# A change to a kernel

A Trainium2 kernel in raw Bass. Each change is traced through the code before it is run; then its result is given, and at the end why.

## The inputs

From the reference program:

~~~python
D_MODEL = 1024
BATCH = 1
SEQ = 256
DEPTH = 2
GRID_W = 64
CTX_LEN = 256
W_CONV = D_MODEL
W_LRU = D_MODEL
W_EVEN = W_CONV + W_LRU
N_LRU_HEADS = 8
LRU_HEAD_DIM = W_LRU // N_LRU_HEADS
CONV_WIDTH = 31
CONV_PAD = (15, 15)
SHORT_CONV_WIDTH = 4
SHORT_CONV_PAD = (2, 1)
LRU_C = 8.0
W_POOL = 2 * D_MODEL
POOL_WINDOWS = (2, 4, 8, 16)
N_POOL_GROUPS = len(POOL_WINDOWS)
POOL_GROUP_DIM = W_POOL // N_POOL_GROUPS
N_EVEN = (DEPTH + 1) // 2
N_ODD = DEPTH // 2
RMS_EPS = 1e-6
LN_EPS = 1e-5
DEPTH_2 = 1
A_HEADS = 4
A_DK = 128
A_DV = 128
A_KW = A_HEADS * A_DK
A_VW = A_HEADS * A_DV
A_CHUNK = 64
B_GROUPS = 4
B_GW = 128
B_W = B_GROUPS * B_GW
B_CHUNK = 2 * GRID_W
D_FF = -(-8 * D_MODEL // (3 * 256)) * 256
N_MOD = 6
EPS = 1e-6
CTX_STATE_COLS = 2 * A_KW + A_VW
IN_COLS = 3 * A_KW + 2 * A_VW + 2 * B_W + 2 * D_MODEL
_drawn_inputs = setup_inputs
def setup_inputs(seed=0):
    out = dict(first_inputs(seed))
    for name, value in second_inputs(seed + 1).items():
        if name != "x":
            out[name + "_2"] = value
    return out
def setup_inputs(seed=0):
    import zlib
    import numpy as np
    out = dict(_drawn_inputs(seed))
    spreads = {}
    factors = {'ev_conv_b': 8.0,
     'ev_ln_g': 5.793,
     'ev_ln_b': 21.59,
     'ev_b_r': 40.606,
     'ev_b_i': 21.451,
     'od_scale': 3.235,
     'ctx_2': 7.93,
     'c_ctx_2': 8.0,
     'b_mod_2': 5.358,
     'g_norm_a_2': 5.222,
     'ln_v_g_2': 8.0,
     'ln_v_b_2': 60.59,
     'b_s_2': 4.482}
    for name, (base, spread) in spreads.items():
        noise = np.random.default_rng([zlib.crc32(name.encode()), seed]).standard_normal(out[name].shape)
        drawn = base * np.exp(spread * noise) if base else spread * noise
        out[name] = __import__('jax').numpy.asarray(drawn.astype(out[name].dtype))
    for name, factor in factors.items():
        out[name] = (out[name] * factor).astype(out[name].dtype)
    return out
~~~

## The kernel

This version passes the check below. Parts that the changes do not touch are left out, as marked.

~~~python
from contextlib import ExitStack
import numpy as np
import concourse.bass as bass
from concourse import mybir
F32 = mybir.dt.float32
F32R = mybir.dt.float32r
I32 = mybir.dt.int32
ALU = mybir.AluOpType
ACT = mybir.ActivationFunctionType
P = 128
D = 1024
T = 256
KT = D // P
RING = 6
BANKS = 4
EPS6, EPS5 = 1e-6, 1e-5
EPS = 1e-6
GRID_W = 64
CONV_TAPS = 31
CONV_LEFT = CONV_TAPS // 2
SCONV_TAPS = 4
SCONV_LEFT = 2
WINDOWS = (2, 4, 8, 16)
HEADS = 4
CHUNK = 64
CHUNKS = T // CHUNK
FF = 2816
FT = FF // P
CV = KT // 2
def tiles_in_order():
# ... lines 31 to 46 left out
    order += [("wo", t) for t in range(KT)]
    order += [(n, t) for t in range(FT) for n in ("ua", "ub")]
    order += [(n, t) for t in range(KT) for n in ("d0", "d1", "d2")]
    return order
ORDER = tiles_in_order()
TILE = {key: n for n, key in enumerate(ORDER)}
NTILES = len(ORDER)
def psum_groups():
    place, n = {}, 0
    for name, t in ORDER:
        if name == "gate":
            continue
        if name == "cv":
            group = ("conv", t // 4)
        elif name in ("oa", "ob"):
            group = ("oab", t)
        elif name in ("d0", "d1", "d2"):
            group = ("dn", t)
        else:
            group = (name, t)
        if group not in place:
            place[group] = (n % BANKS, n // BANKS)
            n += 1
        place[(name, t)] = place[group]
    return place
PLACE = psum_groups()
SPLIT_NAMES = ("xb", "ou", "og", "oa", "ob", "f", "i", "q", "u", "v", "o", "ga2", "gb2", "pa", "pb", "wo", "ua", "ub",
               "d0", "d1", "d2")
HALVED = [n for n, key in enumerate(ORDER) if key[0] in SPLIT_NAMES]
NTH = {n: i for i, n in enumerate(HALVED)}
HI_RING = 6
MOD_TILES = KT + 3 * KT + 6 * KT
MOD_SLOTS = 4
PARAMS = [
    ("norm_g", 16), ("mod_b", 48), ("ev_conv_w", 31 * 8), ("ev_conv_b", 8), ("ev_ln_g", 8), ("ev_ln_b", 8),
    ("ev_sconv_w", 32), ("ev_sconv_b", 8), ("ev_b_r", 16), ("ev_b_i", 16), ("ev_lam", 16), ("od_scale", 16),
    ("final_g", 8), ("b_mod_2", 48), ("g_mix_2", 8), ("g_ffn_2", 8), ("lb_gamma_2", 16), ("g_norm_a_2", 1),
    ("ln_v_g_2", 4), ("ln_v_b_2", 4), ("g_final_2", 8),
]
COL = {}
_n = 0
for _name, _cols in PARAMS:
    COL[_name] = _n
    _n += _cols
NCOLS = _n
CONSTS = [("ident", P), ("ones", T), ("restart_f", T), ("restart_b", T), ("inv_count", len(WINDOWS) * GRID_W)]
CON = {}
# ... lines 94 to 97 left out
NCONS = _n
class Steps:
    def __init__(self, eng, sem):
        self.eng, self.sem, self.n = eng, sem, 0
    def do(self, ins):
        ins.then_inc(self.sem, 1)
        self.n = self.n + 1
        return self.n
    def sync(self, n=None):
        self.eng.wait_ge(self.sem, self.n if n is None else n)
def build(nc, ins, out):
    with ExitStack() as ctx:
        base = nc.sbuf_base + (-nc.sbuf_base) % 32
        def at(name, kib, shape, dt=F32):
            return nc.alloc_sbuf_tensor_at(name, [P] + shape, dt, offset=base + int(kib * 1024))
        def sem(name):
            return ctx.enter_context(nc.semaphore(name))
# ... lines 115 to 119 left out
        gb2 = at("gb2", 68, [KT, T])
# ... lines 121 to 129 left out
        W = 94
        ident = con[:, CON["ident"]:CON["ident"] + P]
        ones = con[:, CON["ones"]:CON["ones"] + P]
        def col(name, n=0, k=1):
            return cols[:, COL[name] + n:COL[name] + n + k]
        used = [0]
        def columns(n):
            used[0] += n
            assert used[0] <= 448
            return small[:, used[0] - n:used[0]]
# ... lines 140 to 147 left out
        XW = T + SCONV_TAPS
        ga = at("ga", W, [KT, T])
        LB = 4
        PAIR_BUF = (0, 2, 0, 2)
        lr = at("lr", W + 16, [LB, 2, 2 * T])
        li = at("li", W + 32, [LB, 2, 2 * T])
        la = at("la", W + 48, [LB, 2, 2 * T])
        gb = at("gb", W + 64, [KT, T])
        stmp = at("stmp", W + 72, [4, 2, T])
        lnsq = at("lnsq", W + 72, [KT, T])
        xpad = at("xpad", W + 80, [KT, 2, XW])
        UW = T + CONV_TAPS + 1
        upad = at("upad", W + 96.25, [KT, UW])
        lnt = at("lnt", W + 96.25, [8, T])
        conv = at("conv", W + 105.25, [KT, T])
        sq1 = at("sq1", W, [KT, T])
        t1 = at("t1", W + 8, [KT, T])
        PW = GRID_W + 16
        ROWS = T // GRID_W
        opad = at("opad", W + 16, [16, ROWS, PW])
        og = at("og", W + 36, [16, T])
        d_in = at("d_in", W + 52, [16, T])
        win = [at("win0", W + 68, [16, PW]), at("win1", W + 73, [16, PW])]
        y_hi = at("y_hi", W + 78, [16, T], F32R)
        vr1 = at("vr1", W + 94, [T])
        h1_hi = at("h1_hi", W + 97.25, [KT, T], F32R)
        h1_lo = at("h1_lo", W + 105.25, [KT, T], F32R)
        y_lo = at("y_lo", W + 97.25, [16, T], F32R)
        yt = at("yt", W + 8, [4, 2, T])
        ctx2T = at("ctx2T", W, [KT, T])
        sqc = at("sqc", W + 16, [KT, T])
        sq2 = at("sq2", W + 24, [KT, T])
        vr = at("vr", W + 32, [4, T])
        t2 = at("t2", W + 68, [KT, T])
        h2o_hi = at("h2o_hi", W + 36, [KT, T], F32R)
        h2o_lo = at("h2o_lo", W + 44, [KT, T], F32R)
        h2c_hi = at("h2c_hi", W + 52, [KT, T], F32R)
        h2c_lo = at("h2c_lo", W + 60, [KT, T], F32R)
        Lg = at("Lg", W, [2, HEADS, 2, T])
        Kk = at("Kk", W + 16, [2, HEADS, 2, T])
        kdT = at("kdT", W + 32, [HEADS, 2, P])
        u2 = at("u2", W + 52, [HEADS, T])
        v2 = at("v2", W + 56, [HEADS, T])
        St = at("St", W + 60, [CHUNKS, HEADS, P])
        tq = at("tq", W + 68, [HEADS, T])
        qi = at("qi", W + 72, [HEADS, T])
        ki = at("ki", W + 76, [HEADS, T])
        V = at("V", W + 80, [HEADS, 2, T])
        q = at("q", W + 88, [HEADS, T])
        og2 = at("og2", W + 92, [HEADS, T])
        vtok = at("vtok", W + 96.25, [2, 2, HEADS, P])
        wsT = at("wsT", W + 104.25, [HEADS, P])
        bsr = at("bsr", W + 106.25, [HEADS * P])
        sc = at("sc", W + 108.25, [HEADS * 2, P])
        tri = at("tri", W + 112.25, [2, P], I32)
        vn = at("vn", W + 80, [HEADS, T])
        vsq = at("vsq", W + 84, [HEADS, T])
        ga2 = at("ga2", W, [KT, T])
        vt = at("vt", W + 16, [2, HEADS, P])
        ob = at("ob", W + 20, [HEADS, T])
        osq = at("osq", W + 68, [HEADS, T])
        ors = at("ors", W + 72, [HEADS, T])
# ... lines 210 to 222 left out
        ps = [ctx.enter_context(nc.psum_tensor(f"ps{j}", [P, 2 * T], F32)) for j in range(BANKS)]
        px = [ctx.enter_context(nc.psum_tensor(f"px{j}", [P, 2 * T], F32)) for j in range(4)]
        raw_in = [sem(f"raw_in{j}") for j in range(RING)]
        w_hi_ready, w_lo_ready = sem("w_hi_ready"), sem("w_lo_ready")
        tile_done = sem("tile_done")
        ps_free = [sem(f"ps_free{j}") for j in range(BANKS)]
        mod0_in = [sem(f"mod0_in{n}") for n in range(KT)]
        modw_in = [sem(f"modw_in{j}") for j in range(MOD_SLOTS)]
        modw_used = [sem(f"modw_used{j}") for j in range(MOD_SLOTS)]
        in_cc, in_con, in_x, in_ctx, in_crow = (sem(n) for n in ("in_cc", "in_con", "in_x", "in_ctx", "in_crow"))
        in_crow2 = sem("in_crow2")
        xn_ready = sem("xn_ready")
        modc_ready = sem("modc_ready")
        pre_ready = sem("pre_ready")
        act_hi = sem("act_hi")
        h0_hi = sem("h0_hi")
        y_rounded, y_ready, ff_ready = sem("y_rounded"), sem("y_ready"), sem("ff_ready")
        h0_ready = sem("h0_ready")
        h_ready = sem("h_ready")
        u_ready = sem("u_ready")
        cv_ready = sem("cv_ready")
        conv_done = sem("conv_done")
        ya_ready, yb_ready = sem("ya_ready"), sem("yb_ready")
        d_ready, oa_ready, ob_ready, m_ready = sem("d_ready"), sem("oa_ready"), sem("ob_ready"), sem("m_ready")
        cc_ready = sem("cc_ready")
        crow_ready = sem("crow_ready")
        sq_ready = sem("sq_ready")
        stat_done = sem("stat_done")
        var_ready = sem("var_ready")
        sd_ready = sem("sd_ready")
        mod0_rows = sem("mod0_rows")
        mod0_out = sem("mod0_out")
        mod0_done = sem("mod0_done")
        softplus_in = sem("softplus_in")
        softplus_ex = sem("softplus_ex")
        lru_cols = sem("lru_cols")
        gates_pe = sem("gates_pe")
        gates_out = sem("gates_out")
        exp_ready = sem("exp_ready")
# ... lines 262 to 295 left out
        def psum_of(name, t):
            return ps[PLACE[(name, t)][0]]
        def emptied(eng, name, t):
            bank, before = PLACE[(name, t)]
            eng.wait_ge(ps_free[bank], before + 1)
        def free_of(name, t):
            return ps_free[PLACE[(name, t)][0]]
        @block.sync
        def _(sp):
# ... lines 305 to 309 left out
            for k in range(KT):
                sp.dma_start(m0[:, k, :], ins["mod0_w"][k]).then_inc(mod0_in[k], 16)
            def weights(first, end):
                for n in range(first, end):
                    if n >= RING:
                        sp.wait_ge(tile_done, n - RING + 1)
                    sp.dma_start(raw[n % RING][:], ins["stream"][n]).then_inc(raw_in[n % RING], 16)
# ... lines 317 to 334 left out
        def _(pool):
            for t in range(MOD_TILES):
                j = t % MOD_SLOTS
                if t >= MOD_SLOTS:
                    pool.wait_ge(modw_used[j], t // MOD_SLOTS)
                elif t == 0:
                    pool.wait_ge(mod0_in[KT - 1], 16)
                pool.dma_start(modw[j][:], ins["mod_w"][t]).then_inc(modw_in[j], 16)
        @block.tensor
        def _(pe):
            def first_modulation():
                for k in range(KT):
                    pe.wait_ge(mod0_in[k], 16)
                    for n in range(4):
                        last = pe.matmul(ps[n][0:2, :], ccs[:, 2 * k:2 * k + 2], m0[:, k, n * 2 * T:(n + 1) * 2 * T],
                                         start=(k == 0), stop=(k == KT - 1))
                        if k == KT - 1:
                            last.then_inc(mod0_rows, 1)
                for n in range(2 * KT):
                    pe.wait_ge(mod0_out, n // 4 + 1)
                    last = pe.transpose(px[3][:, 2 * n:2 * n + 2], mrow[0:2, n * P:(n + 1) * P], ident[0:2, 0:2])
                last.then_inc(mod0_done, 1)
            def stats(bank, squares, ready, signal=sq_ready, tiles=KT):
                for k in range(tiles):
                    pe.wait_ge(signal, ready + k + 1)
                    last = pe.matmul(bank[:, 0:T], ones, squares(k), start=(k == 0),
                                     stop=(k == tiles - 1))
                last.then_inc(stat_done, 1)
            def weights(name, t):
                n = TILE[(name, t)]
                pe.wait_ge(raw_in[n % RING], 16 * (n // RING + 1))
                return raw[n % RING]
            def bank_of(name, t):
                bank, before = PLACE[(name, t)]
                if before:
                    pe.wait_ge(ps_free[bank], before)
                return ps[bank]
            def half(name, t, moving, width=T, ready=None, tiles=KT, first=True, last=True):
                w = weights(name, t)
                o = bank_of(name, t) if first else psum_of(name, t)
                for k in range(tiles):
                    if ready is not None:
                        pe.wait_ge(ready[0], ready[1] + k + 1)
                    mm = pe.matmul(o[:, 0:width], w[:, k, :], moving(k), start=(first and k == 0),
                                   stop=(last and k == tiles - 1))
                mm.then_inc(tile_done, 1)
            def split_weights(name, t):
                n = TILE[(name, t)]
                pe.wait_ge(w_lo_ready, NTH[n] + 1)
                return w_hi[NTH[n] % HI_RING], w_lo[n % RING]
            def three(o, wh, wl, hi, lo, start, stop):
                pe.matmul(o, wh, hi, start=start, stop=False)
                pe.matmul(o, wh, lo, start=False, stop=False)
                return pe.matmul(o, wl, hi, start=False, stop=stop)
            def thirds(name, t, hi, lo, width=T, ready=None, tiles=KT, first=True, last=True):
                wh, wl = split_weights(name, t)
                o = bank_of(name, t) if first else psum_of(name, t)
                for k in range(tiles):
                    if ready is not None:
                        pe.wait_ge(ready[0], ready[1] + k + 1)
                    mm = three(o[:, 0:width], wh[:, k, :], wl[:, k, :], hi(k), lo(k), first and k == 0,
                               last and k == tiles - 1)
                mm.then_inc(tile_done, 1)
            pe.wait_ge(in_con, 32)
            stats(px[0], lambda k: sq0[:, k, :], 0)
# ... lines 400 to 402 left out
            for t in range(KT):
                wh, wl = split_weights("xb", t)
                o = bank_of("xb", t)
                for k in range(KT):
# ... lines 407 to 410 left out
                    mm = three(o[:, :], wh[:, k, :], wl[:, k, :], h_hi[:, :, k, :], h_lo[:, :, k, :], k == 0, k == KT - 1)
                mm.then_inc(tile_done, 1)
            def own(k):
                return h[:, 1, k, :]
# ... lines 415 to 419 left out
            def gates(pair):
                w = weights("gate", pair)
                for e in range(2):
                    head = 2 * pair + e
                    for b in range(4):
                        if head:
                            pe.wait_ge(gates_out, 4 * (head - 1) + b + 1)
                        mm = pe.matmul(px[b][:, :], w[:, 4 * e + b, :], xpad[:, head, :, SCONV_LEFT:SCONV_LEFT + T],
                                       start=True, stop=True)
                        mm.then_inc(tile_done if e == 1 and b == 3 else gates_pe, 1)
            pe.wait_ge(u_ready, KT)
            gates(0)
            for t in range(3):
                half("gb", t, own)
            for c in range(CV):
                o = bank_of("cv", 4 * c)
                pe.wait_ge(cv_ready, c + 1)
                for part in range(4):
                    w = weights("cv", 4 * c + part)
                    taps = min(8, CONV_TAPS - 8 * part)
                    for k in range(taps):
                        n = 8 * part + k
                        mm = pe.matmul(o[:, 0:T], w[:, k, :], upad[:, CV + c, n:n + T], start=(n == 0),
                                       stop=(n == CONV_TAPS - 1))
                    mm.then_inc(tile_done, 1)
            pe.wait_ge(gates_out, 8)
            gates(1)
# ... lines 447 to 454 left out
            def ya(t, **more):
                half("ya", t, lambda k: conv[:, k, :], **more)
            ya(0, ready=(ya_ready, 0))
            ya(1)
            gates(3)
            for t in range(2, KT):
                ya(t)
            half("yb", 0, lambda k: gb[:, k, :], ready=(yb_ready, 0))
            for t in range(1, KT):
                half("yb", t, lambda k: gb[:, k, :])
            stats(px[0], lambda k: sq1[:, k, :], 2 * KT)
            h1 = (lambda k: h1_hi[:, k, :], lambda k: h1_lo[:, k, :])
            for t in range(2 * KT):
                thirds("ou", t, *h1, ready=(h_ready, 0) if t == 0 else None)
            for t in range(2 * KT):
                thirds("og", t, *h1)
            for t in range(KT):
                w, o = weights("grp", t), bank_of("grp", t)
                pe.wait_ge(d_ready, t // 2 + 1)
                for e in range(2):
                    for k in range(4):
                        mm = pe.matmul(o[:, e * T:(e + 1) * T], w[:, 4 * e + k, :], d_in[:, 4 * (t // 2) + k, :],
                                       start=(k == 0), stop=(k == 3))
                mm.then_inc(tile_done, 1)
            stats(px[1], lambda k: sqc[:, k, :], 3 * KT)
            for t0_ in range(0, KT, 4):
                for t in range(t0_, t0_ + 4):
                    thirds("oa", t, lambda k: y_hi[:, k, :], lambda k: y_lo[:, k, :], last=False,
                           ready=(y_ready, 0) if t == 0 else None)
                for t in range(t0_, t0_ + 4):
                    thirds("ob", t, lambda k: y_hi[:, KT + k, :], lambda k: y_lo[:, KT + k, :], first=False,
                           ready=(y_ready, KT) if t == 0 else None)
            both = ((h2o_hi, h2o_lo), (h2c_hi, h2c_lo))
            for s in (1, 0):
                hi, lo = both[s]
                for t in range(4):
                    wh, wl = split_weights("f", t)
                    o = bank_of("f", t) if s else psum_of("f", t)
                    for k in range(KT):
                        if t == 0:
                            pe.wait_ge(h_ready, (KT if s else 2 * KT) + k + 1)
                        mm = three(o[:, s * T:(s + 1) * T], wh[:, k, :], wl[:, k, :], hi[:, k, :], lo[:, k, :], k == 0,
                                   k == KT - 1)
                    if s == 0:
                        mm.then_inc(tile_done, 1)
                    elif t == 0:
                        stats(px[0], lambda k: sq2[:, k, :], 4 * KT)
                    elif t == 3:
                        stats(px[2], lambda k: sqc[:, k, :], 5 * KT)
            def both_tokens(name, t):
                wh, wl = split_weights(name, t)
                o = bank_of(name, t)
                for s in range(2):
                    hi, lo = both[s]
                    for k in range(KT):
                        mm = three(o[:, s * T:(s + 1) * T], wh[:, k, :], wl[:, k, :], hi[:, k, :], lo[:, k, :], k == 0,
                                   k == KT - 1)
                mm.then_inc(tile_done, 1)
            for t in range(4, 2 * HEADS):
                both_tokens("f", t)
            for t in range(HEADS):
                both_tokens("i", t)
            own2 = (lambda k: h2o_hi[:, k, :], lambda k: h2o_lo[:, k, :])
            thirds("q", 0, *own2)
            for s in range(2):
                for n in range(2):
                    for hd in range(HEADS):
                        if s == 0 and n == 0:
                            emptied(pe, "i", hd)
                        last = pe.transpose(px[2 * s + n][:, hd * P:(hd + 1) * P], V[:, hd, s, n * P:(n + 1) * P], ident)
                    last.then_inc(hg_pe, 1)
            for t in range(1, HEADS):
                thirds("q", t, *own2)
            def keys(d, s):
                for n in range(2):
                    pe.wait_ge(hg_act, 4 + 4 * d)
                    for hd in range(2):
                        for tile in range(2):
                            last = pe.transpose(px[n][:, (2 * hd + tile) * P:(2 * hd + tile + 1) * P],
                                                Kk[:, d, 2 * n + hd, s, tile * P:(tile + 1) * P], ident)
                    last.then_inc(hg_pe, 1)
            def context_state(d):
                pe.wait_ge(hg_act, 4 + 4 * d + 2)
                for hd in range(HEADS):
                    for tile in range(2):
                        last = pe.matmul(px[0][:, hd * P:(hd + 1) * P], kdT[:, hd, tile, :], vtok[:, 1, tile, hd, :],
                                         start=(tile == 0), stop=(tile == 1))
                last.then_inc(hg_pe, 1)
            def chunk_state(d, n):
                if n == 0:
                    pe.wait_ge(hg_act, 4 + 4 * d + 4)
                if n == 1:
                    pe.wait_ge(hg_dve, 9 * d + 6)
                c = (0, 1, 2)[n] if d == 0 else (3, 2, 1)[n]
                rows = slice((c % 2) * CHUNK, (c % 2 + 1) * CHUNK)
                for hd in range(HEADS):
                    last = pe.matmul(px[n % 2][:, hd * P:(hd + 1) * P], kdT[rows, hd, c // 2, :],
                                     vtok[rows, 0, c // 2, hd, :], start=True, stop=True)
                last.then_inc(hg_pe, 1)
            def scores(d):
                pe.wait_ge(hg_dve, 9 * d + 8)
                for hd in range(HEADS):
                    for tile in range(2):
                        t = slice(tile * P, (tile + 1) * P)
                        r = 2 * (hd % 2) + tile
                        last = pe.matmul(px[hd // 2][:, r * P:(r + 1) * P], ki[:, hd, t], qi[:, hd, t], start=True,
                                         stop=True)
                last.then_inc(hg_pe, 1)
# ... lines 563 to 643 left out
            for t in range(HEADS):
                for name, hi, lo, ready in (("pa", oa_hi, oa_lo, oa_ready), ("pb", ob_hi, ob_lo, ob_ready)):
# ... lines 646 to 648 left out
                    for e in range(2):
                        for k in range(4):
                            mm = three(o[:, e * T:(e + 1) * T], wh[:, 4 * e + k, :], wl[:, 4 * e + k, :], hi[:, k, :],
                                       lo[:, k, :], k == 0, k == 3)
                    mm.then_inc(tile_done, 1)
            wh, wl = split_weights("wo", 0)
            o = bank_of("wo", 0)
            for k in range(KT):
                pe.wait_ge(m_ready, k // 2 + 1)
                mm = three(o[:, 0:T], wh[:, k, :], wl[:, k, :], m_hi[:, k, :], m_lo[:, k, :], k == 0, k == KT - 1)
            mm.then_inc(tile_done, 1)
            for t in range(1, KT):
                thirds("wo", t, lambda k: m_hi[:, k, :], lambda k: m_lo[:, k, :])
# ... lines 662 to 673 left out
        def _(act):
            S = Steps(act, act_step)
            split = [0]
            def highs(name, t):
                while split[0] < len(HALVED) and HALVED[split[0]] <= TILE[(name, t)]:
                    n = HALVED[split[0]]
                    act.wait_ge(raw_in[n % RING], 16 * (n // RING + 1))
                    if split[0] >= HI_RING:
                        act.wait_ge(tile_done, HALVED[split[0] - HI_RING] + 1)
                    act.activation(w_hi[split[0] % HI_RING][:], raw[n % RING][:], ACT.Copy).then_inc(w_hi_ready, 1)
                    split[0] += 1
            def done(name, t):
                highs(*ORDER[min(TILE[(name, t)] + RING - 2, NTILES - 1)])
                act.wait_ge(tile_done, TILE[(name, t)] + 1)
# ... lines 688 to 701 left out
            for n in range(4):
                act.wait_ge(mod0_rows, n + 1)
                act.activation(mrow[0:2, n * 2 * T:(n + 1) * 2 * T], ps[n][0:2, :], ACT.Copy).then_inc(mod0_out, 1)
            highs("xb", 3)
            act.wait_ge(modc_ready, 1)
# ... lines 707 to 714 left out
            def shifted(count, dst, src, shift):
                for k in range(KT):
                    act.wait_ge(pre_ready, count + k + 1)
                    act.activation(dst[:, k, :], src[:, k, :], ACT.Identity, bias=shift[:, k:k + 1]).then_inc(act_hi, 1)
            for t in range(KT):
                done("xb", t)
                act.activation(xpad[:, t, :, SCONV_LEFT:SCONV_LEFT + T],
                               psum_of("xb", t)[:].rearrange("p (s t) -> p s t", s=2), ACT.Copy) \
                   .then_inc(free_of("xb", t), 1)
            for t in range(KT):
                done("va", t)
# ... lines 726 to 732 left out
            def gb_out(t):
                done("gb", t)
                act.activation(gb[:, t, :], psum_of("gb", t)[:, 0:T], ACT.Silu).then_inc(free_of("gb", t), 1)
            def sigmoids(p):
                if p >= 2:
                    act.wait_ge(lru_free, 2 * p - 2)
                for head in (2 * p, 2 * p + 1):
                    for g in range(4):
                        if head % 2 and g == 3:
                            act.wait_ge(tile_done, TILE[("gate", p)] + 1)
                        else:
                            act.wait_ge(gates_pe, 7 * p + 4 * (head % 2) + g + 1)
                        d, dst, bias = g // 2, (li if g % 2 else lr), ("ev_b_i" if g % 2 else "ev_b_r")
                        act.activation(dst[:, PAIR_BUF[p] + head % 2, d, :], px[g][:, :], ACT.Sigmoid,
                                       bias=col(bias, KT * d + head)).then_inc(gates_out, 1)
# ... lines 748 to 762 left out
            def roots(p):
                for head in (2 * p, 2 * p + 1):
                    act.wait_ge(prod_ready, head + 1)
                    r = lr[:, PAIR_BUF[p] + head % 2]
                    act.activation(r, r, ACT.Sqrt).then_inc(root_ready, 1)
# ... lines 768 to 800 left out
            def squares(name, t, dst):
                emptied(act, name, t)
                act.activation(dst[:, t, :], x[:, t, :], ACT.Square).then_inc(sq_ready, 1)
            for t in range(KT):
                done("yb", t)
                squares("yb", t, sq1)
            highs("ou", 3)
            def sqrt_of(n, t):
                act.activation(warm, warm, ACT.Sqrt).then_inc(act_step, 1)
                S.n += 1
                act.wait_ge(var_ready, n)
                S.sync()
                act.activation(t, t, ACT.Sqrt).then_inc(sd_ready, 1)
            sqrt_of(4, vr1[:])
            shifted(0, h1_hi, t1, shift1)
            act.wait_ge(in_crow2, 16)
            act.activation(c_row[:, 2, :], c_row[:, 2, :], ACT.Silu).then_inc(crow_ready, 1)
            act.wait_ge(pads_ready, 1)
            for t in range(2 * KT):
                done("ou", t)
                act.activation(opad[:, t, :, 8:8 + GRID_W],
                               psum_of("ou", t)[:, 0:T].rearrange("p (r c) -> p r c", c=GRID_W), ACT.Copy) \
                   .then_inc(free_of("ou", t), 1)
            for t in range(2 * KT):
                done("og", t)
                act.activation(og[:, t, :], psum_of("og", t)[:, 0:T], ACT.Silu).then_inc(free_of("og", t), 1)
            for t in range(KT):
                done("grp", t)
                emptied(act, "grp", t)
                act.activation(y_hi[:, 2 * t:2 * t + 2, :], yt[:, t % 4], ACT.Copy).then_inc(y_rounded, 1)
            act.wait_ge(in_ctx2, 16)
            for k in range(KT):
                act.activation(sqc[:, k, :], ctx2T[:, k, :], ACT.Square).then_inc(sq_ready, 1)
            sqrt_of(5, vr[:, 0, :])
            highs("oa", 3)
            shifted(KT, h2c_hi, t2, sh2[1])
            for t in range(KT):
                done("ob", t)
                squares("oa", t, sq2)
            highs("f", 3)
            sqrt_of(6, vr[:, 1, :])
# ... lines 842 to 844 left out
            sqrt_of(7, vr[:, 2, :])
            shifted(2 * KT, h2o_hi, t2, sh2[0])
            act.wait_ge(lb_in, 1)
            act.activation(lb_t[0], lb_t[0], ACT.Exp).then_inc(lb_ex, 1)
            act.activation(lb_t[1], lb_t[1], ACT.Exp).then_inc(lb_ex, 1)
            def log_of(d):
                act.wait_ge(fk, d + 1)
                act.activation(Lg[:, d], Lg[:, d], ACT.Ln).then_inc(logf, 1)
            def i_out(t):
                done("i", t)
                act.activation(V[:, t, :, :], psum_of("i", t)[:].rearrange("p (s t) -> p s t", s=2), ACT.Copy) \
                   .then_inc(free_of("i", t), 1)
# ... lines 857 to 879 left out
            def keys_out(d, s):
                for n in range(2):
                    act.wait_ge(hg_pe, 4 + 10 * d + 3 * s + n + 1)
                    act.activation(kdT[:, 2 * n:2 * n + 2, :, :],
                                   px[n][:].rearrange("p (h t d) -> p h t d", h=2, t=2), ACT.Copy) \
                       .then_inc(hg_act, 1)
            def out_of(name, t, dst, func):
                done(name, t)
                act.activation(dst[:, t, :], psum_of(name, t)[:, 0:T], func).then_inc(free_of(name, t), 1)
            exps(0)
            out_of("q", 0, q, ACT.Copy)
            for n in range(4):
                act.wait_ge(hg_pe, n + 1)
                act.activation(vtok[:, n // 2, n % 2, :, :], px[n][:].rearrange("p (h e) -> p h e", h=HEADS),
                               ACT.Copy).then_inc(hg_act, 1)
            for t in range(1, HEADS):
                out_of("q", t, q, ACT.Copy)
# ... lines 897 to 906 left out
            for t in range(HEADS):
                emptied(act, "v", t)
            act.activation(vsq[:], v2[:], ACT.Square).then_inc(sg_act, 1)
            out_of("o", 0, og2, ACT.Silu)
            out_of("o", 1, og2, ACT.Silu)
# ... lines 912 to 954 left out
            for t in range(FT):
                done("ua", t)
                if t >= 4:
                    emptied(act, "ub", t - 4)
                act.activation(sa[:, t % 4, :], psum_of("ua", t)[:, 0:T], ACT.Silu).then_inc(free_of("ua", t), 1)
            for t in range(KT):
                done("d2", t)
# ... lines 962 to 964 left out
        def _(v):
            S = Steps(v, dve_step)
            split = [0]
            def lows(name, t):
                while split[0] < len(HALVED) and HALVED[split[0]] <= TILE[(name, t)]:
                    n = HALVED[split[0]]
                    v.wait_ge(w_hi_ready, split[0] + 1)
                    v.tensor_tensor(w_lo[n % RING][:], raw[n % RING][:], w_hi[split[0] % HI_RING][:].bitcast(F32),
                                    ALU.subtract).then_inc(w_lo_ready, 1)
                    split[0] += 1
            def ahead(name, t, by=4):
                lows(*ORDER[min(TILE[(name, t)] + by, NTILES - 1)])
            def done(name, t):
                ahead(name, t)
                v.wait_ge(tile_done, TILE[(name, t)] + 1)
            def tt_(o, a, b, op):
                return v.tensor_tensor(o, a, b, op)
            def modulate(count, src, rstd, scale, shift, tmp, hi, lo):
                for s in range(KT + 2):
                    if s < KT:
                        v.scalar_tensor_tensor(out=tmp[:, s, :], in0=src[:, s, :], scalar=scale[:, s:s + 1], in1=rstd,
                                               op0=ALU.mult, op1=ALU.mult).then_inc(pre_ready, 1)
                    if s >= 2:
                        k = s - 2
                        v.wait_ge(act_hi, count + k + 1)
                        v.scalar_tensor_tensor(out=lo[:, k, :], in0=tmp[:, k, :], scalar=shift[:, k:k + 1],
                                               in1=hi[:, k, :].bitcast(F32), op0=ALU.add,
                                               op1=ALU.subtract).then_inc(h_ready, 1)
            def mod_tiles(g, row):
                for s in range(MOD_SLOTS):
                    t = g * MOD_SLOTS + s
                    v.wait_ge(modw_in[s], 16 * (g + 1))
                    v.scalar_tensor_tensor(out=modw[s][:], in0=modw[s][:], scalar=1.0, in1=c_row[:, row, :],
                                           op0=ALU.mult, op1=ALU.mult,
                                           accum_out=mod[:, t:t + 1]).then_inc(modw_used[s], 1)
# ... lines 1000 to 1068 left out
                def tap(n):
                    return xpad[:, t, :, n:n + T], col("ev_sconv_w", KT * n + t)
# ... lines 1071 to 1080 left out
            def gated(t, sem_):
                emptied(v, "va", t)
                emptied(v, "vg", t)
                mid = upad[:, t, CONV_LEFT:CONV_LEFT + T]
                a = tt_(mid, mid, conv[:, t, :], ALU.mult)
                if sem_ is None:
                    S.do(a)
                else:
                    a.then_inc(sem_, 1)
# ... lines 1090 to 1107 left out
            def mods_used(g):
                for s in range(MOD_SLOTS):
                    v.wait_ge(modw_used[s], g)
            def affine_cols(scale, shift, g, b_name, b0, q0, src=mod):
                S.do(tt_(shift, src[:, q0:q0 + KT], col(b_name, b0, KT), ALU.add))
                S.do(tt_(scale, src[:, q0 + KT:q0 + 2 * KT], col(b_name, b0 + KT, KT), ALU.add))
                S.sync()
                S.do(v.scalar_tensor_tensor(out=scale, in0=scale, scalar=1.0, in1=g, op0=ALU.add, op1=ALU.mult))
# ... lines 1116 to 1181 left out
            S.sync()
            v.tensor_tensor(lnt[:, 3, :], lnt[:, 2, :], lnt[:, 1, :], ALU.subtract).then_inc(var_ready, 1)
            v.wait_ge(sd_ready, 3)
            S.do(v.reciprocal(lnt[:, 4, :], lnt[:, 3, :]))
# ... lines 1186 to 1200 left out
            def add_to_x(name, t, gate):
                done(name, t)
                if name == "yb":
                    emptied(v, "ya", t)
                xt = x[:, t, :]
                v.scalar_tensor_tensor(out=xt, in0=psum_of(name, t)[:, 0:T], scalar=gate[:, t:t + 1],
                                       in1=xt, op0=ALU.mult, op1=ALU.add).then_inc(free_of(name, t), 1)
# ... lines 1208 to 1217 left out
            def rstd(stat, bank, width, eps, t, dst, var_n):
                v.wait_ge(stat_done, stat)
                v.tensor_scalar(t, bank, 1.0 / width, eps, ALU.mult, ALU.add).then_inc(var_ready, 1)
                v.wait_ge(sd_ready, var_n)
                S.do(v.reciprocal(dst, t))
                S.sync()
# ... lines 1224 to 1229 left out
            def window(g):
# ... lines 1231 to 1243 left out
                return src[:, :, 8:8 + GRID_W]
            def inner(g):
                return opad[:, 4 * g:4 * g + 4, :, 8:8 + GRID_W].rearrange("p a r c -> p (a r) c")
            def second_mods(g, s, row, dst, t, last):
                v.wait_ge(modw_in[s], 16 * (g + 1))
                S.sync()
                out_ = modw[s][:] if last else c_row[:, 1, :]
                a = v.scalar_tensor_tensor(out=out_, in0=modw[s][:], scalar=1.0, in1=c_row[:, row, :], op0=ALU.mult,
                                           op1=ALU.mult, accum_out=dst[:, t:t + 1])
                if last:
                    a.then_inc(modw_used[s], 1)
                else:
                    S.do(a)
            v.wait_ge(crow_ready, 2)
            for g in range(len(WINDOWS)):
                for t in range(4 * g, 4 * g + 4):
                    ahead("ou", t)
                    emptied(v, "ou", t)
                mean = window(g)
                c0 = CON["inv_count"] + g * GRID_W
                inv = con[:, c0:c0 + GRID_W].rearrange("p (a c) -> p a c", a=1).to_broadcast([P, 16, GRID_W])
                dg = d_in[:, 4 * g:4 * g + 4, :].rearrange("p a (r c) -> p (a r) c", c=GRID_W)
                S.do(tt_(dg, mean, inv, ALU.mult))
                S.sync()
                v.tensor_tensor(dg, dg, inner(g), ALU.subtract).then_inc(d_ready, 1)
            for g in range(8, 12):
                for s in range(MOD_SLOTS):
                    t = g * MOD_SLOTS + s
                    ahead("og", t - 8 * MOD_SLOTS)
                    emptied(v, "og", t - 8 * MOD_SLOTS)
                    second_mods(g, s, 2, mod_c, t - 4 * KT, False)
                    second_mods(g, s, 0, mod, t, True)
            for t in range(KT + 1):
                if t < KT:
                    done("grp", t)
                    if t >= 4:
                        v.wait_ge(y_ready, 2 * (t - 4) + 2)
                    for e in range(2):
                        emptied(v, "og", 2 * t + e)
                        a = v.scalar_tensor_tensor(
                            out=yt[:, t % 4, e, :], in0=psum_of("grp", t)[:, e * T:(e + 1) * T],
                            scalar=col("od_scale", 2 * t + e), in1=og[:, 2 * t + e, :], op0=ALU.mult, op1=ALU.mult)
                        if e:
                            a.then_inc(free_of("grp", t), 1)
                        else:
                            S.do(a)
                if t >= 1:
                    n = t - 1
                    emptied(v, "grp", n)
                    v.wait_ge(y_rounded, n + 1)
                    v.tensor_tensor(y_lo[:, 2 * n:2 * n + 2, :], yt[:, n % 4], y_hi[:, 2 * n:2 * n + 2, :].bitcast(F32),
                                    ALU.subtract).then_inc(y_ready, 2)
            mods_used(12)
            affine_cols(sc2[0], sh2[0], col("g_mix_2", 0, KT), "b_mod_2", 0, 4 * KT)
# ... lines 1298 to 1315 left out
            S.do(tt_(lb_t[0], g0, lb_t[2], ALU.subtract))
            v.tensor_tensor(lb_t[1], g1, lb_t[2], ALU.subtract).then_inc(lb_in, 1)
            v.wait_ge(lb_ex, 2)
            S.do(tt_(lb_t[1], lb_t[0], lb_t[1], ALU.add))
# ... lines 1320 to 1345 left out
            def scans(d):
                v.wait_ge(logf, d + 1)
                along = slice(None) if d == 0 else slice(None, None, -1)
                starts = con[:, CON["restart_b" if d else "restart_f"]:][:, 0:T]
                all_on = con[:, CON["ones"]:CON["ones"] + T]
                for hd in range(HEADS):
                    for s, keep in ((0, starts), (1, all_on)):
                        S.do(v.tensor_tensor_scan(Lg[:, d, hd, s, along], keep[:, along], Lg[:, d, hd, s, along], 0.0,
                                                  ALU.mult, ALU.add))
                S.sync()
            def chunks(a):
                return a.rearrange("p h (c t) -> p h c t", t=CHUNK)
            def wide(c):
                return c.rearrange("p (h n a) -> p h n a", h=HEADS, a=1).to_broadcast([P, HEADS, CHUNKS, CHUNK])
            def decays(d):
# ... lines 1361 to 1371 left out
                S.sync()
                v.tensor_tensor(chunks(tq[:]), Lx, wide(mids), ALU.subtract).then_inc(hx_dve, 1)
                if d == 0:
                    scans(1)
                lows(*(("q", 0) if d == 0 else ("ga2", 6)))
                v.wait_ge(hx_act, e0 + 8)
                v.tensor_tensor(Lx, wide(bls), Lx, ALU.subtract).then_inc(hx_dve, 1)
                Kc, Kx = Kk[:, d, :, 1, :], Kk[:, d, :, 0, :]
                v.tensor_tensor(Kc, Kc, Lc, ALU.mult).then_inc(hg_dve, 1)
# ... lines 1381 to 1419 left out
            def normalise_v():
# ... lines 1421 to 1427 left out
                S.sync()
                v.tensor_tensor(lnv[:, 3, :], lnv[:, 2, :], lnv[:, 1, :], ALU.subtract).then_inc(var_ready, 1)
                v.wait_ge(sd_ready, 8)
                S.do(v.reciprocal(lnv[:, 1, :], lnv[:, 3, :]))
                S.sync()
                def by_token(a):
                    return a.rearrange("p (n t) -> p n t", n=1).to_broadcast([P, HEADS, T])
# ... lines 1435 to 1456 left out
            S.sync()
            def split_of(hi, lo, src):
                S.do(v.tensor_copy(hi[:], src[:]))
                S.sync()
                return tt_(lo[:], src[:], hi[:].bitcast(F32), ALU.subtract)
# ... lines 1462 to 1471 left out
            v.wait_ge(sg_dve, 2)
            split_of(ob_hi, ob_lo, ob).then_inc(ob_ready, 1)
            lows("pa", 0)
            v.wait_ge(sg_pe, 6)
# ... lines 1476 to 1495 left out
            for t in range(HEADS):
# ... lines 1497 to 1511 left out
                S.sync()
                v.tensor_tensor(m_lo[:, 2 * t:2 * t + 2, :], mt[:, e, 0], mh.bitcast(F32), ALU.subtract).then_inc(m_ready, 1)
            for t in range(KT):
                add_to_x("wo", t, gate2)
# ... lines 1516 to 1524 left out
            for t in range(FT):
# ... lines 1526 to 1528 left out
                fr = ff[:, t % 4, :]
                v.tensor_tensor(fr, psum_of("ub", t)[:, 0:T], sa[:, t % 4, :], ALU.mult).then_inc(free_of("ub", t), 1)
                emptied(v, "ub", t)
                S.do(v.tensor_copy(ff_hi[:, t, :], fr))
                S.sync()
                v.tensor_tensor(ff_lo[:, t, :], fr, ff_hi[:, t, :].bitcast(F32), ALU.subtract).then_inc(ff_ready, 1)
            for t in range(KT):
                add_to_x("d2", t, gate3)
# ... lines 1537 to 1540 left out
def halves(w, tiles, k0=0, n=8):
    w = w[k0 * P:(k0 + n) * P]
    b = w.reshape(n, P, w.shape[1] // P, P)[:, :, list(tiles), :].transpose(2, 1, 0, 3)
    if n < 8:
        b = np.concatenate([b, np.zeros((b.shape[0], P, 8 - n, P), b.dtype)], axis=2)
    return b
def pairs(w):
    return w.reshape(4, P, w.shape[1] // (2 * P), 2, P).transpose(2, 1, 3, 0, 4).reshape(-1, P, 8, P)
# ... lines 1549 to 1561 left out
    tiles["ou"], tiles["og"] = halves(w, range(16)), halves(w, range(16, 32))
    tiles["grp"] = np.concatenate([pairs(g) for g in a["od_w_grp"][0]])
    w = a["od_w_out"][0]
    tiles["oa"], tiles["ob"] = halves(w, range(8), 0), halves(w, range(8), 8)
# ... lines 1566 to 1568 left out
    tiles["ga2"], tiles["gb2"] = halves(w, range(28, 36)), halves(w, range(36, 44))
    tiles["pa"], tiles["pb"] = pairs(a["w_pa_2"][0]), pairs(a["w_pb_2"][0])
    tiles["wo"] = halves(a["w_o_2"][0], range(8))
    w = a["w_up_2"][0]
    tiles["ua"], tiles["ub"] = halves(w, range(FT)), halves(w, range(FT, 2 * FT))
# ... lines 1574 to 1576 left out
def kernel(**inputs):
# ... lines 1578 to 1580 left out
    def feature_major(v):
        return np.ascontiguousarray(v.reshape(T, KT, P).transpose(2, 1, 0))
# ... lines 1583 to 1589 left out
    rows = [np.eye(P), np.ones((P, T)), np.tile(tt % CHUNK != 0, (P, 1)), np.tile(tt % CHUNK != CHUNK - 1, (P, 1)),
            np.tile(1.0 / np.concatenate(count), (P, 1))]
# ... lines 1592 to 1609 left out
    ins = {n: nc.dram_tensor(f"in_{n}", v.shape, mybir.dt.from_np(v.dtype), kind="ExternalInput").ap()
           for n, v in arrays.items()}
    out = nc.dram_tensor("out_xT", (P, KT, T), F32, kind="ExternalOutput").ap()
# ... lines 1613 to 1617 left out
~~~

## The check

Each version is built for the chip and then run in the instruction-level simulator with its race detector on. The run must end, and the outputs must be finite and agree with the reference within bounds. A version can fail by a data race, a semaphore race, a deadlock, NaN or inf, wrong values, a read of memory that it has not written, or a refusal by the build. The simulator fills memory that was never written with NaN and refuses most reads of bytes that still belong to an earlier tile. The race detector takes semaphore waits and drains, with what follows from them, as order. Queue order serves between TensorE's matmuls and transposes, except in the row-tile case below; on another engine it does not order a compute instruction's write after an earlier compute instruction's read, whatever the distance. It also counts as data races, when nothing orders them, two engines on one PSUM bank and 32-partition quadrant, reads included; two matmuls from different row tiles of one tiling mode into one bank and quadrant; and two Pool instructions in which different Q7 cores both read or both write the same 16 partitions, the cores being counted from each operand's start partition. A wait on an engine's compute instruction covers its earlier compute instructions. Most reads of SBUF or PSUM bytes last written under another tensor's name are refused, padding included.

## Change 1, to the kernel above

~~~diff
--- before.py
+++ after.py
@@ -70,7 +70,7 @@
         place[(name, t)] = place[group]
     return place
 PLACE = psum_groups()
-SPLIT_NAMES = ("xb", "ou", "og", "oa", "ob", "f", "i", "q", "u", "v", "o", "ga2", "gb2", "pa", "pb", "wo", "ua", "ub",
+SPLIT_NAMES = ("xb", "ou", "og", "grp", "oa", "ob", "f", "i", "q", "u", "v", "o", "ga2", "gb2", "pa", "pb", "wo", "ua", "ub",
                "d0", "d1", "d2")
 HALVED = [n for n, key in enumerate(ORDER) if key[0] in SPLIT_NAMES]
 NTH = {n: i for i, n in enumerate(HALVED)}
@@ -166,7 +166,9 @@
         ROWS = T // GRID_W
         opad = at("opad", W + 16, [16, ROWS, PW])
         og = at("og", W + 36, [16, T])
-        d_in = at("d_in", W + 52, [16, T])
+        d_hi = at("d_hi", W + 52, [16, T], F32R)
+        d_lo = [at(f"d_lo{g}", W + 16 + 5 * g, [4, T], F32R) for g in range(4)]
+        d_in = at("d_in", W + 78, [16, T])
         win = [at("win0", W + 68, [16, PW]), at("win1", W + 73, [16, PW])]
         y_hi = at("y_hi", W + 78, [16, T], F32R)
         vr1 = at("vr1", W + 94, [T])
@@ -179,10 +181,10 @@
         sq2 = at("sq2", W + 24, [KT, T])
         vr = at("vr", W + 32, [4, T])
         t2 = at("t2", W + 68, [KT, T])
-        h2o_hi = at("h2o_hi", W + 36, [KT, T], F32R)
-        h2o_lo = at("h2o_lo", W + 44, [KT, T], F32R)
-        h2c_hi = at("h2c_hi", W + 52, [KT, T], F32R)
-        h2c_lo = at("h2c_lo", W + 60, [KT, T], F32R)
+        h2_hi = at("h2_hi", W + 36, [2, KT, T], F32R)
+        h2_lo = at("h2_lo", W + 52, [2, KT, T], F32R)
+        h2o_hi, h2c_hi = h2_hi[:, 0], h2_hi[:, 1]
+        h2o_lo, h2c_lo = h2_lo[:, 0], h2_lo[:, 1]
         Lg = at("Lg", W, [2, HEADS, 2, T])
         Kk = at("Kk", W + 16, [2, HEADS, 2, T])
         kdT = at("kdT", W + 32, [HEADS, 2, P])
@@ -243,6 +245,7 @@
         cv_ready = sem("cv_ready")
         conv_done = sem("conv_done")
         ya_ready, yb_ready = sem("ya_ready"), sem("yb_ready")
+        d_raw, d_round = sem("d_raw"), sem("d_round")
         d_ready, oa_ready, ob_ready, m_ready = sem("d_ready"), sem("oa_ready"), sem("ob_ready"), sem("m_ready")
         cc_ready = sem("cc_ready")
         crow_ready = sem("crow_ready")
@@ -469,12 +472,14 @@
             for t in range(2 * KT):
                 thirds("og", t, *h1)
             for t in range(KT):
-                w, o = weights("grp", t), bank_of("grp", t)
-                pe.wait_ge(d_ready, t // 2 + 1)
+                wh, wl = split_weights("grp", t)
+                o = bank_of("grp", t)
+                g = t // 2
+                pe.wait_ge(d_ready, g + 1)
                 for e in range(2):
                     for k in range(4):
-                        mm = pe.matmul(o[:, e * T:(e + 1) * T], w[:, 4 * e + k, :], d_in[:, 4 * (t // 2) + k, :],
-                                       start=(k == 0), stop=(k == 3))
+                        mm = three(o[:, e * T:(e + 1) * T], wh[:, 4 * e + k, :], wl[:, 4 * e + k, :], d_hi[:, 4 * g + k, :],
+                                   d_lo[g][:, k, :], k == 0, k == 3)
                 mm.then_inc(tile_done, 1)
             stats(px[1], lambda k: sqc[:, k, :], 3 * KT)
             for t0_ in range(0, KT, 4):
@@ -504,11 +509,8 @@
             def both_tokens(name, t):
                 wh, wl = split_weights(name, t)
                 o = bank_of(name, t)
-                for s in range(2):
-                    hi, lo = both[s]
-                    for k in range(KT):
-                        mm = three(o[:, s * T:(s + 1) * T], wh[:, k, :], wl[:, k, :], hi[:, k, :], lo[:, k, :], k == 0,
-                                   k == KT - 1)
+                for k in range(KT):
+                    mm = three(o[:, :], wh[:, k, :], wl[:, k, :], h2_hi[:, :, k, :], h2_lo[:, :, k, :], k == 0, k == KT - 1)
                 mm.then_inc(tile_done, 1)
             for t in range(4, 2 * HEADS):
                 both_tokens("f", t)
@@ -823,6 +825,9 @@
                    .then_inc(free_of("ou", t), 1)
             for t in range(2 * KT):
                 done("og", t)
+                for g in {3: (0, 1), 5: (2,), 8: (3,)}.get(t, ()):
+                    act.wait_ge(d_raw, g + 1)
+                    act.activation(d_hi[:, 4 * g:4 * g + 4, :], d_in[:, 4 * g:4 * g + 4, :], ACT.Copy).then_inc(d_round, 1)
                 act.activation(og[:, t, :], psum_of("og", t)[:, 0:T], ACT.Silu).then_inc(free_of("og", t), 1)
             for t in range(KT):
                 done("grp", t)
@@ -1265,11 +1270,16 @@
                 dg = d_in[:, 4 * g:4 * g + 4, :].rearrange("p a (r c) -> p (a r) c", c=GRID_W)
                 S.do(tt_(dg, mean, inv, ALU.mult))
                 S.sync()
-                v.tensor_tensor(dg, dg, inner(g), ALU.subtract).then_inc(d_ready, 1)
+                v.tensor_tensor(dg, dg, inner(g), ALU.subtract).then_inc(d_raw, 1)
             for g in range(8, 12):
                 for s in range(MOD_SLOTS):
                     t = g * MOD_SLOTS + s
                     ahead("og", t - 8 * MOD_SLOTS)
+                    for n in {6: (0, 1), 9: (2,), 12: (3,)}.get(t - 8 * MOD_SLOTS, ()):
+                        v.wait_ge(d_round, n + 1)
+                        part = slice(4 * n, 4 * n + 4)
+                        v.tensor_tensor(d_lo[n][:], d_in[:, part, :], d_hi[:, part, :].bitcast(F32), ALU.subtract) \
+                         .then_inc(d_ready, 1)
                     emptied(v, "og", t - 8 * MOD_SLOTS)
                     second_mods(g, s, 2, mod_c, t - 4 * KT, False)
                     second_mods(g, s, 0, mod, t, True)
~~~

### Trace

1. The diff, in order.
   - `SPLIT_NAMES` gains "grp", so `HALVED`, `NTH`, `w_hi` and `w_lo` now cover the eight grp tiles.
   - `d_hi` takes W+52, four `d_lo{g}` of 4 KiB go at W+16+5g, and `d_in` moves to W+78.
   - Four h2 tensors become `h2_hi` (W+36, 16 KiB) and `h2_lo` (W+52, 16 KiB); the old names become views.
   - Semaphores `d_raw` and `d_round` are new.
   - PE grp uses `three`. `both_tokens` uses one 512-column matmul triple per k.
   - ACT rounds `d_in` into `d_hi` inside the og loop (t = 3, 5, 8).
   - DVE increments `d_raw` after each window and writes `d_lo` at og 6, 9, 12, incrementing `d_ready`.

2. Splitting grp. Does every grp tile get its halves without a cycle? ACT `done("og", 12)` calls `highs` on og 12 + 4 = grp 0, since RING - 2 = 4. DVE `ahead("og", 12)` also reaches grp 0, and `done("grp", t)` goes four further. `highs` waits for `tile_done` of the tile six places back in `HALVED`. For grp 0 that is og 10, which PE finishes without any `d_ready`. `w_lo[n % RING]` shares raw's slot numbering, and raw is refilled only after `tile_done` of n - 6. These counts close.

3. The new waits. Can ACT at og 3 wait for ever on `d_raw` >= 2? The DVE windows need ou 0..15, which ACT emptied before its og loop, and the four `d_raw` increments precede DVE's og work. PE's og 0..3 need lows through og 3, and `ahead("ou", 15)` supplies them. DVE at og 6 waits for `d_round` >= 2, given at ACT's og 3. At og 9 it waits for 3 (ACT og 5), and at og 12 for 4 (ACT og 8). Each is earlier than DVE's own point, so no cycle appears. `d_ready` reaches 4, and PE asks g + 1 = 1..4.

4. `d_lo` over `opad`. `opad` is 16*4*80*4 = 20480 bytes, W+16 to W+36, so group g holds exactly 5 KiB at W+16+5g. `d_lo[g]` therefore covers group g. The DVE read `inner(g)` carries `d_raw`; ACT waits on it, then gives `d_round`, and DVE waits on that before writing `d_lo`. The write after the read is ordered through ACT. PE reads under the `d_lo` name after `d_ready`. Later writers, `sqc` (W+16) and `sq2` (W+24) by ACT, come after `done("grp", 7)`; `vr` (W+32) comes after the stat that follows grp.

5. `d_in` under `y_hi` at W+78..94. `win1` ends at W+78, so they only touch. ACT writes `y_hi[2t, 2t+1]` after `done("grp", t)`. PE ran that tile after `d_ready` t//2 + 1, which follows the DVE read of the same group of `d_in`, and ACT's own read of it precedes `d_round`. The byte ranges agree: tile 2t lies in group t//2. Ordered. `xpad`, the earlier owner of W+80, was read by the gates matmuls, whose `tile_done` precedes yb's, and DVE waits for the yb tiles.

6. `d_hi` at W+52..68 is written by ACT under an F32R name, as `y_hi` is; `la` and `gb` below it are past once ACT has waited for yb 7. DVE reads it through `.bitcast(F32)` after `d_round`. All operands are SBUF, and the ScalarE and VectorE may write there. PE's reads follow `d_ready`, whose chain contains `d_round`.

7. New h2 places. `h2o_hi` W+36..44, `h2c_hi` W+44..52, `h2o_lo` W+52..60, `h2c_lo` W+60..68.
   - Does `h2c_hi` hit `og` (W+36..52) too early? `shifted(KT, h2c_hi, ...)` waits `pre_ready`, given by DVE's modulate after its own grp loop, the reader of `og`. Closed.
   - `h2c_lo` and `h2o_lo` replace `d_hi`, read by PE for grp; DVE passed `done("grp", 7)` first. Closed.
   - The views are indexed `[:, k, :]`, which is a legal re-slice, as in `con[:, ...:][:, 0:T]`.
   - `both_tokens` moves [2, T] = 512 columns into one bank, within the 512-fp32 limit that the Trainium skill's PSUM page states.

8. Who else owns W+52..60 while `h2o_lo` lives? The unchanged lines are `u2 = at("u2", W + 52, [HEADS, T])`, W+52..56, and `v2 = at("v2", W + 56, [HEADS, T])`, W+56..60. Together they cover `h2o_lo` exactly: `u2[:, hd]` is 1 KiB at W+52+hd, the bytes of `h2o_lo[:, hd]`, and `v2[:, hd]` those of `h2o_lo[:, 4 + hd]`. Before the change this place held `h2c_hi`, needed only through f and i.

9. Is `h2o_lo` still read when u2 and v2 are written? `own2 = (lambda k: h2o_hi[:, k, :], lambda k: h2o_lo[:, k, :])` serves q and is the own-token pair. The PE calls for u, v, o, ga2 and gb2 lie in omitted lines 563 to 643. All five names are in `SPLIT_NAMES`, and ga2 and gb2 come from the same stacked weight at columns 28..43. Each such tile needs a hi and a lo moving operand of KT tiles, and the own-token h2 is the pair the printed lines show for it. So u1..u3, the v tiles, and the later own-token tiles read `h2o_lo` at every k.

10. First trips of u. PE runs tile u0, then `tile_done`; some engine empties it into `u2[:, 0]`, the bytes of `h2o_lo[:, 0]`. Printed ACT lines show `emptied(act, "v", t)` before reading `v2`, so the buffers are filled around those tiles, not after gb2.
   PE's u1 reads `h2o_lo[:, 0]` at k = 0. Its bank wait concerns an earlier group: with four banks, four successive groups occupy different banks, so u1 does not wait for u0's bank to be freed. The emptying engine waits only for u0's `tile_done`, which says nothing of u1's read. Would a different order of tiles close it? As far as the bank waits go, any own-token tile within the next three groups has the same lack of order.

11. Once four groups have passed, the tile reusing u0's bank waits `ps_free`, so it reads after the write, ordered, and finds `u2` bytes where `h2o_lo` is named. That is a refused read, and wrong values besides. `St` at W+60 only covers `h2c_lo`, last used by i, and is harmless.

12. Weighing. The grp split, the d buffers and the new waits hold. The fault is that `h2o_lo` now lies beneath `u2` and `v2` while own-token projections continue. The earliest meeting is the unordered pair of a `u2` write and the next tile's read of `h2o_lo`, so the forecast is a data race. The refused read of foreign bytes is the close second, if the weights for u1 arrive late and that check speaks first. The exact u-phase schedule is in omitted lines, which leaves some doubt.

Verdict before the run: it fails with a data race (chance of passing: 4 in 100).

### Result

The version failed with a data race.

~~~text
RaceCondition: Single-core race (core 0)
WRITE(u2_129) without proper synchronization with prior op READ(h2_lo_125) which is PE instruction #2710, but this WRITE is only synchronized with PE instructions through #2708.
Prior Instruction I-4072 :  PE Matmult out=[dt.float32@ps1_set:[[512, 128], [1, 256]]] in=[dt.float32r@h2_lo_125_set:[[4096, 128], [1, 256]], dt.float32r@w_hi3_64_set:[[1024, 128], [1, 128]]] start_tensor_calc=False stop_tensor_calc=False tile_size=(128, 128) tile_position=(0, 0) 
Current Instruction I-8061 : ACT Activation wait:S[tile_done]>=149 out=[dt.float32@u2_129_set:[[1024, 128], [1, 256]]] in=[dt.float32@ps0_set:[[512, 128], [1, 256]], 0, 1, 0] func=ActivationFunctionType.Gelu_apprx_tanh  update:S[ps_free0]++1
~~~

## Trying a fix

Step 10 found this pair. The WRITE(u2_129) is ACT's emptying of ps0 after tile_done>=149, covering PE through #2708; READ(h2_lo_125), PE #2710, is the next tile's wh-by-lo matmul into ps1. The own-token lo must leave the u2 and v2 bytes, W+52..60.

~~~diff
--- before.py
+++ after.py
@@ -182,6 +182,6 @@
         vr = at("vr", W + 32, [4, T])
         t2 = at("t2", W + 68, [KT, T])
-        h2_hi = at("h2_hi", W + 36, [2, KT, T], F32R)
-        h2_lo = at("h2_lo", W + 52, [2, KT, T], F32R)
+        h2oc = at("h2oc", W + 36, [2, 2, KT, T], F32R)
+        h2_hi, h2_lo = h2oc[:, :, 0], h2oc[:, :, 1]
         h2o_hi, h2c_hi = h2_hi[:, 0], h2_hi[:, 1]
         h2o_lo, h2c_lo = h2_lo[:, 0], h2_lo[:, 1]
~~~

One 32 KiB tensor, token outermost, restores the four old places: own hi W+36, own lo W+44, context hi W+52, context lo W+60. Thus u2, v2 and St cover only context halves, finished with i. The wide matmul stays, with a larger token step. Context hi and lo now replace d_hi, whose reads end before done("grp", 7); own halves replace og as before. Re-slicing the views and later unseen lines leave a small risk. Chance of passing: 92 in 100.

The patched version passed the check.

The run confirms that the wide `both_tokens` matmul still works with the token dimension outermost and that the overlap is gone; the patched version was not run on a chip. It cures the fault by address alone, adds no wait and gives up no part of the change: the grp split stays too. The printed lines read the context halves only for f and i; the try takes lines 563 to 643, which are left out, to hold no later read.

## Why change 1 failed

The deciding rule is that a write to bytes which another engine still reads must be ordered after the last read by a semaphore wait or a drain, directly or through what follows from them. The check and its message supply it. Before the change `h2c_hi` stood under `u2` and `v2`, and the printed code reads it only for f and i, so the layout gave the protection. A chip would be harmed: the engines run unsynchronised, and own-token matmuls after the write would take `u2` values as `h2o_lo`. The Trainium skill's overview page calls such unsynced access a real hazard.

The trace in hindsight. The forecast was right, by the right cause. Steps 8 to 10 decided it, and what they say of u0 and u1 holds. Step 9 inferred from `SPLIT_NAMES` and `own2` that the omitted u tiles read `h2o_lo`; the message shows an `h2_lo` read that nothing orders against the `u2` write, which settles that doubt. Step 10's "some engine" is ACT, with Gelu. Step 11's refused read was not reached, since the race came first. The patched version keeps the grp split, the `d_lo` buffers and the new waits, so its pass bears out steps 2 to 6.

To carry over. When a change reorders buffers at fixed offsets, list every other name placed on the moved bytes and check that the tensor now beneath it has had its last read, ordered by a wait or a drain, directly or through a chain, before that name is first written.
